# Gated trunk layer with top-k paged attention, spatial gating and linear recurrence

A Trainium2 kernel in Tile, and a series of changes to it. Each change is traced through the code, then its result is given.

The kernel streams weight tiles through SBUF, splits each tile of `wall` into a high and a low float32r part, and multiplies them on TensorE against split activations. Each call of `product` ends in `tasks.run()`, which advances a tick counter and resumes the generators (`post_v`, `top_k`, `sample` and others) due at that tick; a `yield n` puts the rest of a generator n ticks later in the issue order. Large tiles share six slots of tag "big", short-lived rows share twelve slots of tag "w", and PSUM tiles rotate under three tags. Keys and values of the paged caches are fetched by `gather` into `S["gk"]` and `S["gv"]`, one pair of heads at a time. The framework records which instruction reads and writes each tile and places the semaphore waits; a slot is reused only after every accessor of its tile has finished.

## The inputs

The reference program's inputs, by name, type and shape:

~~~text
x_prompt: float32 [1, 256, 2048]
x_sample: float32 [8, 1, 2048]
c_prompt: float32 [1, 2048]
c_sample: float32 [8, 2048]
cache_k: float32 [1, 20, 128, 4, 128]
cache_v: float32 [1, 20, 128, 4, 128]
cache_kidx: float32 [1, 20, 128, 64]
state_conv: float32 [1, 8, 3, 2048]
state_h: float32 [1, 8, 2048]
page_table: int32 [8, 2]
w_mod: float32 [1, 2048, 6144]
b_mod: float32 [1, 6144]
g_pre: float32 [1, 2048]
w_in: float32 [1, 2048, 22608]
g_v: float32 [1, 2048]
w_s: float32 [1, 8, 128, 128]
b_s: float32 [1, 8, 128]
w_conv: float32 [1, 4, 2048]
b_conv: float32 [1, 2048]
w_rg_a: float32 [1, 16, 128, 128]
b_rg_a: float32 [1, 2048]
w_rg_x: float32 [1, 16, 128, 128]
b_rg_x: float32 [1, 2048]
lam: float32 [1, 2048]
w_pa: float32 [1, 2048, 2048]
w_pb: float32 [1, 2048, 2048]
w_pc: float32 [1, 2048, 2048]
w_out: float32 [1, 2048, 2048]
g_post: float32 [1, 2048]
~~~

## The kernel

This version passes the check below. Parts that the changes do not touch are left out, as marked.

~~~python
from collections import defaultdict
from contextlib import ExitStack
import concourse.bass as bass
import concourse.tile as tile
from concourse import mybir
from concourse._compat import with_exitstack
F32 = mybir.dt.float32
F32R = mybir.dt.float32r
I32 = mybir.dt.int32
AF = mybir.ActivationFunctionType
OP = mybir.AluOpType
PSUM = bass.MemoryType.PSUM
P = 128
D = 2048
KB = D // P
NP = 256
NS = 8
T = NP + NS
PAGES = 2
N_PHYS = 20
KEYS = 257
EPS = 1e-6
FILL = -3.0e38
TAKEN = -3.4e38
MASKED = -1.0e30
TOPK = 64
SCALE = 128.0 ** -0.5
U, VA, ZA, XB, ZB, Q, K, V, QI, KI, WI, ZC, GM = (
    0, 2048, 4096, 6144, 8192, 10240, 12288, 12800, 13312, 14336, 14400, 14416, 16464)
ORDER = [("ki", 0)]
# ... lines 31 to 37 left out
EARLY = 32
PIECES = [(0, 1), (1, 1), (2, 2), (4, 4), (8, 4), (12, 4)]
GATES = [(0, 8), (8, 8)]
NRAW = 6
AHEAD = 2
NEAR = 60
CUT = 2
MOD_BY = 22
def _mods():
    out, off = [], 0
    for width in [256 * nk for _, nk in PIECES] + [128 * nk for _, nk in GATES]:
        per = max(1, 1024 // width)
        out.append([])
        for k in range(0, KB, per):
            out[-1].append((width, list(range(k, k + per)), off))
            off += width * per * P
    return out
MODS = _mods()
def _stream():
    items, n = [("m", 0, i) for i in range(len(MODS[0]))], 0
    for q, (k0, nk) in enumerate(PIECES):
        ms = [("m", q + 1, i) for i in range(len(MODS[q + 1]))] if q + 1 < len(PIECES) else []
        done = 0
        for j in range(0, EARLY, 8 // nk):
# ... lines 62 to 75 left out
STREAM = _stream()
C_GPRE, C_GV, C_GPOST, C_BMOD, C_BCONV, C_WCONV, C_BA, C_BX, C_LAM, C_SH, C_SC, C_END = (
    0, 16, 32, 48, 96, 112, 176, 192, 208, 224, 352, 736)
class Tasks:
    def __init__(self):
        self.at = defaultdict(list)
        self.now = 0
    def spawn(self, gen, delay=1):
        self.at[self.now + delay].append(gen)
    def run(self):
        for gen in self.at.pop(self.now, []):
            d = next(gen, None)
            if d is not None:
                self.at[self.now + d].append(gen)
        self.now += 1
    def drain(self):
        while self.at:
            self.run()
@with_exitstack
def trunk_kernel(ctx: ExitStack, tc: tile.TileContext, a: dict, o: dict):
    nc = tc.nc
    act, dve, pool, pe, sp = nc.scalar, nc.vector, nc.gpsimd, nc.tensor, nc.sync
    const = ctx.enter_context(tc.tile_pool(name="const", bufs=1))
    big = ctx.enter_context(tc.tile_pool(name="big", bufs=6))
    wpool = ctx.enter_context(tc.tile_pool(name="wpool", bufs=1))
    work = ctx.enter_context(tc.tile_pool(name="work", bufs=1))
    ps = ctx.enter_context(tc.tile_pool(name="ps", bufs=1, space=PSUM))
    phase = ExitStack()
    ctx.enter_context(tc.manual_schedule())
    def slot(name, dt=F32, shape=(P, KB, T)):
        return big.tile(list(shape), dt, name=name, tag="big")
    def w(name, n=T, dt=F32):
        return work.tile([P, n], dt, name=name, tag="w", bufs=12)
    def acc(name):
        return ps.tile([P, 512], F32, name=name, tag="acc", bufs=3)
    def pss(name):
        return ps.tile([P, 512], F32, name=name, tag="s", bufs=3)
    def pst(name):
        return ps.tile([P, 512], F32, name=name, tag="t", bufs=2)
    copy = lambda out, x, scale=1.0: act.activation(out, x, AF.Copy, scale=scale)
    mul = lambda out, x, y: dve.tensor_tensor(out, x, y, OP.mult)
    add = lambda out, x, y: dve.tensor_tensor(out, x, y, OP.add)
# ... lines 118 to 120 left out
    ct = const.tile([P, KB, 9], F32, name="ct")
    sp.dma_start(ct.rearrange("p k r -> p (k r)"), a["cT"])
    par = const.tile([P, C_END], F32, name="par")
    cpad = const.tile([P, KB, 32], F32, name="cpad")
    pool.memset(cpad, 0.0)
    ones = const.tile([P, P], F32, name="ones")
# ... lines 127 to 132 left out
    ident = const.tile([P, P], F32, name="ident")
    dve.tensor_scalar(ident, jp, 0.0, None, op0=OP.is_equal)
    def prm(c, k, n=1):
        return par[:, c + k:c + k + n]
    mA = const.tile([P, KB, 9], F32, name="mA")
    mB = const.tile([P, KB, 9], F32, name="mB")
    mG = const.tile([P, KB, 9], F32, name="mG")
    bsc1 = const.tile([P, KB], F32, name="bsc1")
    hb = const.tile([P, 2 * KB], F32, name="hb")
    sqacc = const.tile([P, T], F32, name="sqacc")
    vsr = const.tile([P, KB, NS], F32, name="vsr")
    rowc = const.tile([P, 16], F32, name="rowc")
    xs = const.tile([P, KB, NS], F32, name="xs")
    st = par[:, C_SC:C_END].rearrange("p (k j b) -> p k j b", k=KB, j=3)
    h0 = par[:, C_SH:C_SC].rearrange("p (k b) -> p k b", k=KB)
    tch = w("tch")
    ctf = ct.rearrange("p k r -> p (k r)")
    act.activation(tch[:, :KB * 9], ctf, AF.Tanh, scale=0.5)
    stt(ctf, tch[:, :KB * 9], 1.0, ctf, OP.add, OP.mult)
    dve.tensor_scalar(cpad[:, :, 0:9], ct, 0.5, None, op0=OP.mult)
    cp = phase.enter_context(tc.tile_pool(name="attn", bufs=1))
    def ctile(name, shape, dt=F32, bufs=1):
        return cp.tile(list(shape), dt, name=name, tag=name, bufs=bufs)
    pti = ctile("pti", [P, 16], I32)
    sp.dma_start(pti, bass.AP(tensor=a["pt"].tensor, offset=0, ap=[[0, P], [1, 16]]))
    pages = [nc.values_load(pti[0:1, i:i + 1], engines=[mybir.EngineType.SP], min_val=0, max_val=N_PHYS - 1,
                            skip_runtime_bounds_check_because="a page table holds pages of the caches")
             for i in range(NS * PAGES)]
    sli = ctile("sli", [NS, 32], I32)
    pool.iota(sli.rearrange("p (c s h) -> p c s h", c=4, s=2), pattern=[[-2, 4], [-1, 2], [0, 4]], base=0,
              channel_multiplier=1)
    sel = ctile("sel", [NS, 4, 32])
    dve.memset(sel, 0.0)
    dve.tensor_scalar(sel[:, :, 0:8], sli.rearrange("p (c x) -> p c x", c=4), 0.0, None, op0=OP.is_equal)
    rep = ctile("rep", [16, NS, 16])
    dve.tensor_copy(rep, ident[0:16, None, 0:16].to_broadcast([16, NS, 16]))
    blk = ctile("blk", [P, NS])
    dve.memset(blk, 1.0)
    pool.affine_select(blk, blk, [[-16, NS]], OP.is_ge, 0.0, base=0, channel_multiplier=1)
    pool.affine_select(blk, blk, [[16, NS]], OP.is_ge, 0.0, base=15, channel_multiplier=-1)
    qipad = ctile("qipad", [P, 4, 64])
    pool.memset(qipad, 0.0)
    qpad = [ctile(f"qpad{i}", [P, 4, 64]) for i in range(2)]
    ppad = [ctile(f"ppad{i}", [P, PAGES, 4, 64]) for i in range(2)]
    for x in (*qpad, *ppad):
        pool.memset(x, 0.0)
    items = STREAM
    m0 = len(MODS[0])
    RAW = {}
    S = {}
    rawx = slot("rawx", shape=(P, 4, 8 * P))
    free = [(wpool.tile([P, 8 * P], F32, name=f"raw{n}"), True) for n in range(NRAW)]
    free += [(rawx[:, n, :], False) for n in range(4)]
    lent = max(i for i, it in enumerate(items) if it[0] == "m" and it[1] < len(PIECES))
    def room(n):
        if n > lent:
            free[:] = [x for x in free if x[1]]
        return n < len(items) and len(free) > 0
    def load(i):
        it = items[i]
        RAW[i] = free.pop(0)
        r = RAW[i][0]
        if it[0] == "m":
            width, ks, off = MODS[it[1]][it[2]]
            n = width * len(ks)
            sp.dma_start(r[:, :n], bass.AP(tensor=a["wmod"].tensor, offset=off, ap=[[n, P], [1, n]]))
        else:
            sp.dma_start(r, a["wall"][it[1]])
    def used(i):
        free.append(RAW.pop(i))
        return free[-1][0]
    NEAR = 60
    SPLIT = {}
    n_split = [0]
    todo = []
    def split_plan(n=AHEAD):
        if loaded <= NEAR:
            n = min(n, 1)
        while len(SPLIT) <= n:
# ... lines 212 to 218 left out
            wh = wpool.tile([P, 8 * P], F32R, name="wh", tag="wh", bufs=AHEAD + 1)
            wl = wpool.tile([P, 8 * P], F32R, name="wl", tag="wl", bufs=AHEAD + 1)
# ... lines 221 to 223 left out
    def split_high(n=0):
        i, wh, _, c = todo[n]
        copy(wh[:, c], RAW[i][0][:, c])
    def split_low():
        i, wh, wl, c = todo.pop(0)
        sub(wl[:, c], RAW[i][0][:, c], f32(wh[:, c]))
        if c.stop == 8 * P:
            used(i)
    def split_some(n=None):
        for _ in range(len(todo) if n is None else min(n, len(todo))):
            split_high()
            split_low()
    def rstd(out, x, more=None):
        n = out.shape[1]
        v, t = w("nv")[:, 0:n], w("nt")[:, 0:n]
        dve.tensor_scalar(v, x, 1.0 / D, EPS, op0=OP.mult, op1=OP.add)
        if more is not None:
            stt(v, more, 1.0 / D, v, OP.mult, OP.add)
        act.activation(out, v, AF.Sqrt)
        dve.reciprocal(out, out)
        mul(t, out, out)
        stt(t, t, -0.5, v, OP.mult, OP.mult)
        stt(out, t, 1.5, out, OP.add, OP.mult)
# ... lines 247 to 262 left out
    for i in range(4):
        sp.dma_start(xr[:, 4 * i:4 * i + 4, :], a["xT"][:, 4 * i:4 * i + 4, :])
    loaded = 0
    while room(loaded):
        load(loaded)
        loaded += 1
        if loaded == 2:
            sp.dma_start(par[:, 0:C_SH], a["par"][:, 0:C_SH])
        if loaded == m0 + 6:
            sp.dma_start(par[:, C_SH:C_END], a["par"][:, C_SH:C_END])
    act.activation(w("warm")[:, 0:1], ones[:, 0:1], AF.Sqrt)
    sums = [sqacc, w("sqacc2")]
    for k in range(KB):
        s = w("xsq")
        act.activation(sums[k] if k < 2 else s, xr[:, k, :], AF.Square)
        if k > 1:
            add(sums[k % 2], sums[k % 2], s)
    def norm_x():
        add(sqacc, sums[0], sums[1])
        rows = rstd_rows([sqacc])
        next(rows)
        yield
        r = next(rows)
        mul(xr[:, 0, :], xr[:, 0, :], r)
        yield
        copy(sqacc, r)
        for k in range(1, KB):
            pool.tensor_tensor(xr[:, k, :], xr[:, k, :], sqacc, OP.mult)
# ... lines 291 to 296 left out
    part = [slot("part0"), slot("part1")]
    tasks = Tasks()
    MOD = {}
    done_h = set()
    def groups_of(q):
        width = MODS[q][0][0]
        groups = min(4, width // P)
        return groups, width // groups
    def mod_item(i):
# ... lines 306 to 316 left out
        if m == len(MODS[q]) - 1:
# ... lines 318 to 329 left out
            elif q < len(PIECES):
                tasks.spawn(mod_piece(q), 0)
                if q == len(PIECES) - 1:
                    gather_kix()
            else:
                tasks.spawn(mod_gate(q - len(PIECES)), 1)
    def mod_turn(q, ms):
        groups, n = groups_of(q)
        r = 32 * groups
        pt = pss("modT")
        for b in range(n // P):
            pe.transpose(pt[:, b * P:b * P + r], ms[0:r, b * P:(b + 1) * P], ident[0:r, 0:r])
        return pt[:, 0:n].rearrange("p (b g r) -> p b g r", b=n // P, g=4)
    def mod_rows(q):
        groups, n = groups_of(q)
        ms = w("ms")
        copy(ms[0:32 * groups, 0:n], MOD.pop(q)[0:32 * groups, 0:n])
        return ms
    def by_k(x, g):
        return x.rearrange("p (g b) r -> p b g r", g=g)
    def by_k1(x, g):
        b = x.shape[1] // g
        return x.rearrange("p (g b) -> p b g", g=g)[:, :, :, None].to_broadcast([P, b, g, 9])
    def mod_piece(q):
# ... lines 354 to 365 left out
        for k in range(k0, k0 + nk + 1):
            if k < k0 + nk:
                h = hs[k] = w("h_")
                x, m, b = xr[:, k, 0:NP], mA[:, k, 0:1], mB[:, k, 0:1]
                dve.tensor_scalar(h[:, 0:NP], x, m, b, op0=OP.mult, op1=OP.add)
                act.activation(hh[:, k, 0:NP], x, AF.Identity, bias=b, scale=m)
                if k == k0:
                    copy(hh[:, ks, NP:T], samples)
                    sub(hl[:, ks, NP:T], samples, f32(hh[:, ks, NP:T]))
            if k > k0:
                sub(hl[:, k - 1, 0:NP], hs[k - 1][:, 0:NP], f32(hh[:, k - 1, 0:NP]))
                done_h.add(k - 1)
            yield 1
    def mod_gate(q):
        k0, nk = GATES[q]
        ms = mod_rows(len(PIECES) + q)
        yield 1
        pt = mod_turn(len(PIECES) + q, ms)
        ks = slice(k0, k0 + nk)
        add(by_k(mG[:, ks, :], 4), pt[:, :, :, 0:9], by_k1(prm(C_BMOD, 2 * KB + k0, nk), 4))
        mul(mG[:, ks, :], mG[:, ks, :], prm(C_GPOST, k0, nk)[:, :, None].to_broadcast([P, nk, 9]))
    def gather_kix():
        kix = S["kix"] = slot("kix", shape=(P, NS, KEYS))
        for b in range(NS):
            for g in range(PAGES):
                i = b * PAGES + g
                for h in (0, 64):
                    sp.dma_start(kix[h:h + 64, b, g * P:(g + 1) * P], a["cidx"][bass.ds(pages[i] * 64, 64), :])
    kT = ctile("kT", [P, 4, T])
    vn = ctile("vn", [P, 2, 512])
    vsb = ctile("vsb", [P, 512])
    wiT = ctile("wiT", [16, T])
    kiT = ctile("kiT", [P, T])
    wn = ctile("wn", [P, 2, 16])
    wsel = ctile("wsel", [P, NS])
    score = ctile("score", [P, 384])
    bias = ctile("bias", [P, 384])
    rs = ctile("rs", [P, 2 * KEYS])
    ss, biasr = rs[0:NS, 0:KEYS], rs[:, KEYS:2 * KEYS]
    vs8 = rs[0:NS, 0:512]
    kih, kil = (ctile(name, [P, NP], F32R) for name in ("kih", "kil"))
    def at(name, n=384, bufs=4):
        return cp.tile([P, n], F32, name=name, tag="at", bufs=bufs)
    def post_ki(j, src):
        copy(wiT, src[0:16])
        copy(kiT[64:P, :], src[64:P])
        sp.dma_start(kiT[0:64, :], kiT[64:P, :])
        pool.dma_start(o["ki"], kiT[64:P, :])
        pool.tensor_copy(S["kix"][64:P, :, 256], kiT[64:P, NP:T])
        yield 1
        p = pst("wiP")
        for c in range(2):
            pe.transpose(p[:, c * 16:c * 16 + 16], wiT[:, c * P:(c + 1) * P], ident[0:16, 0:16])
        pe.matmul(p[:, 32:32 + NS], rep.rearrange("p b h -> p (b h)"), wiT[:, NP:T], start=True, stop=True,
                  skip_group_check=True)
        dve.tensor_scalar(wn.rearrange("p c h -> p (c h)"), p[:, 0:32], 1.0 / 32, None, op0=OP.mult)
        stt(wsel, p[:, 32:32 + NS], 1.0 / 32, blk, OP.mult, OP.mult)
        yield 2
        copy(kih, kiT[:, 0:NP])
        sub(kil, kiT[:, 0:NP], f32(kih))
        pool.tensor_copy(S["kix"][0:64, :, 256], kiT[0:64, NP:T])
    def post_k(j, src):
        copy(kT[:, j, :], src)
        if j == 3:
            pool.dma_start(o["k"], kT)
        return
        yield
    def post_v(j, src):
        vt = w("vt")
        copy(vt, src)
        pool.dma_start(o["v"][j], vt)
        yield 1
        p = pst("vP")
        for c in range(2):
            pe.transpose(p[:, c * P:(c + 1) * P], vt[:, c * P:(c + 1) * P], ident)
        pe.transpose(p[0:NS, 256:384], vt[:, NP:T], ident)
        dve.tensor_copy(vn[:, :, j * P:(j + 1) * P], p[:, 0:256].rearrange("p (c d) -> p c d", c=2))
        dve.tensor_copy(vs8[:, j * P:(j + 1) * P], p[0:NS, 256:384])
        if j == 3:
            yield 2
            p = pst("vsP")
            pe.matmul(p, sel.rearrange("b c r -> b (c r)"), vs8, start=True, stop=True)
            copy(vsb, p)
    def post_qi(j, src):
# ... lines 450 to 466 left out
        for e in range(2):
            r = at("relu")
            act.activation(r, lg[e][:, 0:384], AF.Relu)
            hd = 2 * j + e
            for c, (lo, hi) in enumerate(((0, P), (P, 384))):
                if hd == 0:
                    dve.tensor_scalar(score[:, lo:hi], r[:, lo:hi], wn[:, c, 0:1], None, op0=OP.mult)
                else:
                    stt(score[:, lo:hi], r[:, lo:hi], wn[:, c, hd:hd + 1], score[:, lo:hi], OP.mult, OP.add)
        if j == 7:
            tasks.spawn(top_k(), 1)
    def causal(x, fill):
        pool.affine_select(x[:, 0:P], x[:, 0:P], [[-1, P]], OP.is_ge, fill, base=0, channel_multiplier=1)
        pool.affine_select(x[:, P:384], x[:, P:384], [[-1, NP]], OP.is_ge, fill, base=P, channel_multiplier=1)
    def top_k():
        causal(score, FILL)
        p = pss("slP")
        for s in range(2):
            for c in range(4):
                b = 2 * c + s
                pe.matmul(p[32 * c:32 * c + 32, 0:KEYS], qipad[:, c, 32 * s:32 * s + 32], S["kix"][:, b, :],
                          start=s == 0, stop=s == 1, skip_group_check=True)
        sr = at("srelu")
        act.activation(sr[:, 0:KEYS], p[:, 0:KEYS], AF.Relu)
        yield 1
        p = pst("ssP")
        pe.matmul(p[0:NS, 0:KEYS], wsel, sr[:, 0:KEYS], start=True, stop=True)
        copy(ss, p[0:NS, 0:KEYS])
        mx = [ctile(f"mx{i}", [P, 8]) for i in range(3)]
        for r in range(TOPK // 8):
            for i, x in enumerate((score[:, P:384], score[:, 0:P])):
                dve.max(mx[i], x)
                dve.match_replace(x, mx[i], x, TAKEN)
            yield 2
        dve.tensor_scalar(bias, score, -3.35e38, MASKED, op0=OP.is_gt, op1=OP.mult)
        causal(bias, MASKED)
        S["gk"] = slot("gk", shape=(P, NS * PAGES, 2, P))
        S["gv"] = slot("gv", shape=(P, NS * PAGES, 2, P))
        gather(0, "gk")
        gather(0, "gv")
        yield 1
        for r in range(TOPK // 8):
            dve.max(mx[2][0:NS], ss)
            dve.match_replace(ss, mx[2][0:NS], ss, TAKEN)
            if r % 2:
                yield 1
        yield 2
        dve.tensor_scalar(ss, ss, -3.35e38, MASKED, op0=OP.is_gt, op1=OP.mult)
        yield 1
        p = pst("brP")
        pe.matmul(p[:, 0:KEYS], sel.rearrange("b c r -> b (c r)"), ss, start=True, stop=True)
        copy(biasr, p[:, 0:KEYS])
    def post_va(j, src):
        if j == 0:
            S["vA"] = slot("vA", shape=(P, 2, D))
        g = w("ga")
        act.activation(g, src, AF.Gelu_apprx_tanh)
        s = w("gsq")
        act.activation(s, g, AF.Square)
        if j == 0:
            pool.tensor_copy(sqacc, s)
        else:
            pool.tensor_tensor(sqacc, sqacc, s, OP.add)
        pool.tensor_copy(vsr[:, j, :], g[:, NP:T])
        yield 2
        p = pst("vaP")
# ... lines 533 to 535 left out
        if j == KB - 1:
            yield 56
            p = pst("vnP")
            for c in range(2):
                pe.matmul(p[:, c:c + 1], sqacc[:, c * P:(c + 1) * P], ones[:, 0:1], start=True, stop=True,
                          skip_group_check=True)
            pe.matmul(p[:, 2:2 + NS], ones, sqacc[:, NP:T], start=True, stop=True, skip_group_check=True)
            r = const.tile([P, 10], F32, name="vrs")
            rstd(r, p[:, 0:10])
            for c in range(2):
                yield 1
                dve.tensor_scalar(S["vA"][:, c, :], S["vA"][:, c, :], r[:, c:c + 1], None, op0=OP.mult)
            yield 1
            mul(vsr, vsr, r[:, None, 2:10].to_broadcast([P, KB, NS]))
            mul(vsr, vsr, prm(C_GV, 0, KB)[:, :, None].to_broadcast([P, KB, NS]))
            pool.dma_start(o["gv"], vsr)
    def post_q(h, src):
        n, hh4 = divmod(h, 4)
        if h == 0:
            S["oc"] = slot("oc")
        qt = w("qt")
        copy(qt, src)
        qs = qt[:, NP:T].rearrange("p (c s) -> p c s", c=4)
        for s in range(2):
            dve.tensor_copy(qpad[n % 2][:, :, 36 * s + hh4], qs[:, :, s])
        if hh4 == 3:
            tasks.spawn(sample(n), 5 if n == 2 else 3)
        yield 1
        p = pss("sP")
        pe.matmul(p[:, 0:P], qt[:, 0:P], kT[:, n, 0:P], start=True, stop=True, skip_group_check=True)
        pe.matmul(p[:, P:384], qt[:, P:NP], kT[:, n, 0:NP], start=True, stop=True, skip_group_check=True)
        yield 1
        e = at("e")
        m = softmax(e, [(p[:, 0:P], bias[:, 0:P], 0, P), (p[:, P:384], bias[:, P:384], P, 384)])
        yield 2
        p = pst("pT")
        for i in range(3):
            pe.transpose(p[:, i * P:(i + 1) * P], e[:, i * P:(i + 1) * P], ident)
        et = at("et")
        copy(et, p[:, 0:384])
        yield 2
        p = pst("oP")
        pe.matmul(p[:, 0:NP], vn[:, 0, n * P:(n + 1) * P], et[:, 0:NP], start=True, stop=False,
                  skip_group_check=True)
        pe.matmul(p[:, P:NP], vn[:, 1, n * P:(n + 1) * P], et[:, NP:384], start=False, stop=True,
                  skip_group_check=True)
        copy(S["oc"][:, h, 0:NP], p[:, 0:NP])
    def softmax(e, parts):
        m = ctile("sm", [P, 8], bufs=4)
        for i, (s, b, lo, hi) in enumerate(parts):
            dve.tensor_tensor_reduce(out=e[:, lo:hi], in0=s, in1=b, op0=OP.add, op1=OP.max, scale=1.0,
                                     scalar=FILL, accum_out=m[:, i:i + 1])
        k = len(parts)
        dve.tensor_scalar(m[:, 2:2 + k], m[:, 0:k], -SCALE, None, op0=OP.mult)
        for i, (s, b, lo, hi) in enumerate(parts):
            act.activation(e[:, lo:hi], e[:, lo:hi], AF.Exp, bias=m[:, 2 + i:3 + i], scale=SCALE,
                           accum_out=m[:, 4 + i:5 + i])
        dve.reciprocal(m[:, 6:6 + k], m[:, 4:4 + k])
        for i, (s, b, lo, hi) in enumerate(parts):
            dve.tensor_scalar(e[:, lo:hi], e[:, lo:hi], m[:, 6 + i:7 + i], None, op0=OP.mult)
    def gather(pair, what):
        c = a["ck" if what == "gk" else "cv"]
        for i in range(NS * PAGES):
            sp.dma_start(S[what][:, i].rearrange("p n x -> p (n x)"),
                         c[bass.ds(pages[i] * P, P), pair * 2 * P:(pair + 1) * 2 * P])
    def sample(n):
        gk, gv = S["gk"], S["gv"]
        h = n % 2
        yield 1
        p = pss("ssP")
        for s in range(2):
            for c in range(4):
                b = 2 * c + s
                pe.matmul(p[32 * c:32 * c + 32, 0:NP], qpad[n % 2][:, c, 32 * s:32 * s + 32],
                          gk[:, PAGES * b:PAGES * b + PAGES, h, :], start=s == 0, stop=s == 1,
                          skip_group_check=True)
        for s in range(2):
            for c in range(4):
                b = NP + 2 * c + s
                pe.matmul(p[32 * c:32 * c + 32, NP:KEYS], qpad[n % 2][:, c, 32 * s:32 * s + 32],
                          kT[:, n, b:b + 1], start=False, stop=s == 1, skip_group_check=True)
        if n == 1:
            gather(1, "gk")
        yield 1
        e = at("se")
        softmax(e, [(p[:, 0:KEYS], biasr, 0, KEYS)])
        yield 1
        p = pst("spT")
        for i in range(2):
            pe.transpose(p[:, i * P:(i + 1) * P], e[:, i * P:(i + 1) * P], ident)
        pv = p[:, 0:256].rearrange("p (g c x) -> p g c x", g=2, c=4)
        for s in range(2):
            dve.tensor_copy(ppad[n % 2][:, :, :, 36 * s:36 * s + 4], pv[:, :, :, 4 * s:4 * s + 4])
        yield 1
        p = pst("soP")
        first = True
        for s in range(2):
            for g in range(PAGES):
                for c in range(4):
                    pe.matmul(p[32 * c:32 * c + 32, 0:P], ppad[n % 2][:, g, c, 32 * s:32 * s + 32],
                              gv[:, (2 * c + s) * PAGES + g, h, :], start=first, stop=s == 1 and g == 1,
                              skip_group_check=True)
                first = False
        if n == 1:
            gather(1, "gv")
        so = at("so")
        stt(so[:, 0:P], vsb[:, n * P:(n + 1) * P], e[:, 256:257], p[:, 0:P], OP.mult, OP.add)
        yield 1
        p = pst("soT")
        pe.transpose(p[:, 0:P], so[:, 0:P], ident)
        for h in range(4):
            dve.tensor_copy(S["oc"][:, 4 * n + h, NP:T].rearrange("p (c s) -> p c s", c=4),
                            p[:, 0:P].rearrange("p (c s h) -> p c s h", c=4, s=8)[:, :, 0:2, h])
    def hi_lo(j, x, scale=1.0, pair=None):
        ah, al = pair or (S["ah"], S["al"])
        copy(ah[:, j, :], x, scale)
        if scale == 1.0:
            sub(al[:, j, :], x, f32(ah[:, j, :]))
        else:
            stt(al[:, j, :], x, scale, f32(ah[:, j, :]), OP.mult, OP.subtract)
    def operands(j):
        if j == 0:
            S["ah"] = slot("ah", F32R)
            S["al"] = slot("al", F32R)
    def silu2(src):
        t = w("tz")
        act.activation(t, src, AF.Tanh, scale=0.5)
        d = w("dz")
        stt(d, t, 1.0, src, OP.add, OP.mult)
        return d
    def post_zc(j, src):
        d = silu2(src)
        if j < 8:
            yield 8 - j
        operands(j)
        x = w("xc_")
        stt(x, S["oc"][:, j, :], 0.5, d, OP.mult, OP.mult)
        hi_lo(j, x)
    G = {}
    def post_g(j, src):
        t = G[j] = w("tg")
        act.activation(t, src, AF.Tanh, scale=0.5)
        return
        yield
    def post_pc(j, src):
        if j == 0:
            S["mg"] = slot("mg")
        stt(S["mg"][:, j, :], G.pop(j), 1.0, src, OP.add, OP.mult)
        return
        yield
    def post_pa(j, src):
        x = w("gp")
        stt(x, G.pop(j), 1.0, src, OP.add, OP.mult)
        pool.tensor_tensor(S["mg"][:, j, :], S["mg"][:, j, :], x, OP.add)
        return
        yield
    def post_g1(j, src):
        act.activation(S["tg"][:, j, :], src, AF.Tanh, scale=0.5)
        return
        yield
    def post_pb(j, src):
        if j == 0:
            S["mh"] = slot("mh", F32R)
            S["ml"] = slot("ml", F32R)
        x = w("gp")
        stt(x, S["tg"][:, j, :], 1.0, src, OP.add, OP.mult)
        add(x, x, S["mg"][:, j, :])
        hi_lo(j, x, 0.5, (S["mh"], S["ml"]))
        return
        yield
    def post_u(j, src):
        operands(j)
        g = j // 2
        gu = w("gu")
        act.activation(gu, src, AF.Gelu_apprx_tanh)
        p = pss("spP")
        for c in range(2):
            pe.matmul(p[:, c * P:(c + 1) * P], S["vA"][:, c, j * P:(j + 1) * P], S["wsT"][:, g, :], start=True,
                      stop=True, skip_group_check=True)
        yield 1
        x = w("sp")
        stt(x[:, 0:NP].rearrange("p (c i) -> p c i", c=2), p[:, 0:NP].rearrange("p (c i) -> p c i", c=2),
            prm(C_GV, j), S["bsb"][:, None, g, :].to_broadcast([P, 2, P]), OP.mult, OP.add)
        dve.tensor_scalar(x[:, NP:T], vsr[:, j, :], rowc[:, g:g + 1], rowc[:, 8 + g:9 + g], op0=OP.mult, op1=OP.add)
        mul(x, x, gu)
        G[j] = x
    def post_za(j, src):
        d = silu2(src)
        x = G.pop(j)
        stt(x, x, 0.5, d, OP.mult, OP.mult)
        hi_lo(j, x)
        return
        yield
    def post_xb(j, src):
# ... lines 730 to 733 left out
        taps = [prm(C_WCONV, i * KB + j) for i in range(4)]
        act.activation(xc[:, 0:NP], src[:, 0:NP], AF.Identity, bias=prm(C_BCONV, j), scale=taps[3])
        for i in range(3):
            stt(xc[:, 0:NP], xp[:, i:i + NP], taps[i], xc[:, 0:NP], OP.mult, OP.add)
        stt(xc[:, NP:T], src[:, NP:T], taps[3], S["cs"][:, j, :], OP.mult, OP.add)
        pool.tensor_copy(S["convo"][:, j, 0:3], xp[:, NP:NP + 3])
        pool.tensor_copy(S["convo"][:, j, 19:27], xp[:, 3 + NP:3 + T])
        yield 1
        wgh, wgl, xch, xcl = S["gate"]
# ... lines 743 to 752 left out
        tr, ti = w("tr"), w("ti")
        act.activation(tr, p[0][:, 0:T], AF.Tanh, bias=hb[:, j:j + 1], scale=0.5)
        act.activation(ti, p[1][:, 0:T], AF.Tanh, bias=hb[:, KB + j:KB + j + 1], scale=0.5)
        dve.tensor_scalar(tr, tr, 1.0, S["cl"][:, j:j + 1], op0=OP.add, op1=OP.mult)
        aa, th = w("aa"), w("th")
        act.activation(aa, tr, AF.Exp)
        act.activation(th, tr, AF.Tanh, scale=-1.0)
        stt(ti, ti, 1.0, xc, OP.add, OP.mult)
        a2 = w("a2")
        pool.tensor_tensor(a2, aa, aa, OP.mult)
        stt(th, a2, 1.0, th, OP.add, OP.mult)
        yield 1
        act.activation(th, th, AF.Sqrt, scale=0.25)
        mul(ti, ti, th)
        h = w("h")
        dve.tensor_tensor_scan(h[:, 0:NP], aa[:, 0:NP], ti[:, 0:NP], 0.0, OP.mult, OP.add)
        mul(h[:, NP:T], aa[:, NP:T], h0[:, j, :])
        add(h[:, NP:T], h[:, NP:T], ti[:, NP:T])
        pool.tensor_copy(S["hout"][:, j, :], h[:, NP - 1:T])
        yield 1
        x = w("hx")
        stt(x, h, 0.5, G.pop(j), OP.mult, OP.mult)
        hi_lo(j, x)
        if j == KB - 1:
            pool.dma_start(o["conv"], S["convo"])
            pool.dma_start(o["h"], S["hout"])
    def post_zb(j, src):
        G[j] = silu2(src)
        return
        yield
    def post_out(j, src):
        if j == 0:
            S["o"] = slot("o")
            S["x"] = slot("x", shape=(P, 2, D))
            sp.dma_start(S["x"], a["xp"].rearrange("(c p) d -> p c d", c=2))
            act.activation(w("warm")[:, 0:1], ones[:, 0:1], AF.Sqrt)
        s = sqacc if j == 0 else w("osq")
        act.activation(s, src, AF.Square)
        if 0 < j < KB - 1:
            pool.tensor_tensor(sqacc, sqacc, s, OP.add)
# ... lines 793 to 797 left out
    POST = dict(ki=post_ki, k=post_k, v=post_v, qi=post_qi, va=post_va, q=post_q, zc=post_zc, g2=post_g, pc=post_pc,
                u=post_u, za=post_za, g0=post_g, pa=post_pa, xb=post_xb, zb=post_zb, g1=post_g1, pb=post_pb,
                out=post_out)
    def start_a():
        phase.close()
        ab = phase.enter_context(tc.tile_pool(name="branches", bufs=1))
        S["wsT"] = ab.tile([P, 8, P], F32, name="wsT")
        S["bsb"] = ab.tile([P, 8, P], F32, name="bsb")
        sp.dma_start(S["wsT"], a["wsT"])
        sp.dma_start(S["bsb"].rearrange("p g i -> p (g i)"),
                     bass.AP(tensor=a["bs"].tensor, offset=0, ap=[[0, P], [1, 1024]]))
        sp.dma_start(rowc, bass.AP(tensor=a["bs"].tensor, offset=1024, ap=[[0, P], [1, 16]]))
        pool.affine_select(S["wsT"], S["wsT"], [[0, 8], [1, P]], OP.is_ge, 0.0, base=0, channel_multiplier=-1)
        S["tg"] = ab.tile([P, KB, T], F32, name="tg")
        S["xp"] = [ab.tile([P, 3 + T], F32, name=f"xp{i}") for i in range(3)]
        for x in S["xp"]:
            pool.memset(x[:, 0:3], 0.0)
        S["gate"] = [ab.tile([P, 2, P], F32R, name=f"wg{i}") for i in range(2)]
        S["gate"] += [ab.tile([P, T], F32R, name=f"xcs{i}") for i in range(2)]
        S["convo"] = ab.tile([P, KB, 27], F32, name="convo")
        S["hout"] = ab.tile([P, KB, 9], F32, name="hout")
        S["cl"] = ab.tile([P, KB], F32, name="cl")
        log_sigmoid(ab, S["cl"], prm(C_LAM, 0, KB))
        pool.tensor_copy(S["convo"][:, :, 3:19].rearrange("p k (j b) -> p k j b", j=2), st[:, :, 1:3, :])
        cs = S["cs"] = ab.tile([P, KB, NS], F32, name="cs")
        ct_ = ab.tile([P, KB, NS], F32, name="ct_")
        for i in range(3):
            x = ct_ if i else cs
            taps = prm(C_WCONV, i * KB, KB)[:, :, None].to_broadcast([P, KB, NS])
            pool.tensor_tensor(x, st[:, :, i, :], taps, OP.mult)
            y = x if i else prm(C_BCONV, 0, KB)[:, :, None].to_broadcast([P, KB, NS])
            pool.tensor_tensor(cs, cs, y, OP.add)
    def log_sigmoid(ab, out, x):
        t = [ab.tile([P, KB], F32, name=f"ls{i}") for i in range(4)]
        dve.tensor_scalar(t[0], x, -1.0, None, op0=OP.mult)
        dve.tensor_tensor(t[0], t[0], x, OP.min)
        act.activation(t[0], t[0], AF.Exp)
        dve.tensor_scalar(t[1], t[0], 2.0, None, op0=OP.add)
        dve.reciprocal(t[1], t[1])
# ... lines 837 to 846 left out
    def start_b():
        S["wrg"] = slot("wrg", shape=(P, 2, KB, P))
        sp.dma_start(S["wrg"], a["wrg"])
    BEFORE = {("pc", 8): start_a, ("pa", 2): start_b}
    RHS = dict(pc="a", pa="a", pb="a", out="m")
    ACC = {}
    def product(j, k0, nk, wh, wl):
# ... lines 854 to 858 left out
        if early or k0 == 0:
            ACC[j] = pss("acc") if early and not last and j % 4 == 3 else acc("acc")
        c = ACC[j]
        xh, xl = {None: (hh, hl), "a": (S.get("ah"), S.get("al")), "m": (S.get("mh"), S.get("ml"))}[RHS.get(kind)]
        assert RHS.get(kind) or done_h.issuperset(range(k0, k0 + nk))
        for kk in range(nk):
            k = k0 + kk
            for n, (x, y) in enumerate(((wh, xh), (wh, xl), (wl, xh))):
                pe.matmul(c[:, 0:T], x[:, kk * P:(kk + 1) * P], y[:, k, :],
                          start=n == 0 and (kk == 0 if early else k == 0),
                          stop=n == 2 and (kk == nk - 1 if early else k == KB - 1))
        if early:
            pj = part[j // KB][:, j % KB, :]
            if k0 == 0:
                (copy if j % 2 else dve.tensor_copy)(pj, c[:, 0:T])
            elif not last:
                add(pj, c[:, 0:T], pj)
            else:
                x = w("sum")
                add(x, c[:, 0:T], pj)
                tasks.spawn(POST[kind](f, x), 1)
        elif last:
            tasks.spawn(POST[kind](f, c[:, 0:T]), 1)
        tasks.run()
    for i, it in enumerate(items):
        while room(loaded):
# ... lines 885 to 888 left out
        late = it[0] == 'w' and ORDER[it[2][0][0]][0] == "zb"
        pieces = len(it[2]) if it[0] == "w" else 0
        if i >= m0 and not late:
            split_plan()
            split_some(CUT // 2 if pieces > 2 else None)
        if it[0] == "m":
            mod_item(i)
# ... lines 896 to 903 left out
        if late:
            split_plan(AHEAD - 1)
            split_some()
    tasks.drain()
    banks = {}
    def turn(c, g):
        p = banks[c, g] = (acc if len(banks) < 3 else pss if len(banks) < 5 else pst)("oT")
        for i in range(4):
            pe.transpose(p[:, i * P:(i + 1) * P], S["o"][:, 4 * g + i, c * P:(c + 1) * P], ident)
    def sums_of(p, x):
        for c in range(2):
            pe.matmul(p[:, c:c + 1], x[:, c * P:(c + 1) * P], ones[:, 0:1], start=True, stop=True,
                      skip_group_check=True)
        pe.matmul(p[:, 2:10], ones, x[:, NP:T], start=True, stop=True, skip_group_check=True)
# ... lines 918 to 927 left out
    for c, g in order:
        if (c, g) == (0, 3):
            x = S["o"][:, :, NP:T]
            mul(x, x, r[:, None, 2:10].to_broadcast([P, KB, NS]))
            add(xs, x, xs)
            sp.dma_start(o["ys"], xs)
        y = S["x"][:, c, g * 512:(g + 1) * 512]
        if (c, g) in ((1, 0), (1, 2)):
            t = yt[:, g // 2, :]
            act.activation(t, banks[c, g], AF.Copy, scale=r[:, c:c + 1])
            pool.tensor_tensor(y, y, t, OP.add)
        else:
            stt(y, banks[c, g], r[:, c:c + 1], y, OP.mult, OP.add)
        sp.dma_start(o["yp"][c * P:(c + 1) * P, g * 512:(g + 1) * 512], y)
    phase.close()
def _layout(i):
# ... lines 944 to 949 left out
    for n, (kind, j) in enumerate(ORDER):
        if kind == "ki":
            t = np.zeros((KB, P, P), np.float32)
            v = w_in.reshape(KB, P, -1)
            t[:, :, 0:16] = v[:, :, WI:WI + 16]
            t[:, :, 64:P] = v[:, :, KI:KI + 64]
        else:
            m, c = (i[mats[kind]][0], j * P) if kind in mats else (w_in, cols[kind] + j * P)
            t = m[:, c:c + P].reshape(KB, P, P)
        tiles[n] = t
# ... lines 960 to 970 left out
    def feat(x):
        return np.moveaxis(x.reshape(x.shape[:-1] + (KB, P)), -1, 0)
# ... lines 973 to 979 left out
    ins = dict(
        wall=wall.reshape(-1, P, 8 * P), wmod=wmod, par=par,
        xp=i["x_prompt"][0], xT=feat(x).transpose(0, 2, 1), cT=feat(c).transpose(0, 2, 1).reshape(P, -1),
        pt=i["page_table"].reshape(1, -1),
        ck=i["cache_k"][0].transpose(0, 3, 2, 1).reshape(-1, 4 * P),
        cv=i["cache_v"][0].reshape(-1, 4 * P),
        cidx=i["cache_kidx"][0].transpose(0, 2, 1).reshape(-1, P),
# ... lines 987 to 990 left out
OUTS = dict(yp=(NP, D), ys=(P, KB, NS), k=(P, 4, T), v=(4, P, T), ki=(64, T), conv=(P, KB, 27), h=(P, KB, 9), gv=(P, KB, NS))
def _build(nc, ins):
    a = {n: nc.dram_tensor(f"in_{n}", v.shape, mybir.dt.from_np(v.dtype), kind="ExternalInput").ap()
         for n, v in ins.items()}
    o = {n: nc.dram_tensor(f"out_{n}", s, F32, kind="ExternalOutput").ap() for n, s in OUTS.items()}
    with tile.TileContext(nc) as tc:
        trunk_kernel(tc, a, o)
# ... lines 998 to 1000 left out
    def rows(x):
        return np.ascontiguousarray(x.transpose(2, 1, 0).reshape(x.shape[2], -1))
# ... lines 1003 to 1012 left out
def kernel(**inputs):
    import numpy as np
    import concourse.bacc as bacc
    from concourse.bass_utils import run_bass_kernel_spmd
    ins = _layout({n: np.asarray(v) for n, v in inputs.items()})
    nc = bacc.Bacc("TRN2", target_bir_lowering=False, num_devices=1)
    _build(nc, ins)
    r = run_bass_kernel_spmd(nc, [{f"in_{n}": v for n, v in ins.items()}], core_ids=[0])
    return _results(r.results[0])
~~~

## The check

Each version is built for the chip and then run in the instruction-level simulator with its race detector on. The run must end, and the outputs must be finite and agree with the reference within bounds. A version can fail by a data race (a PSUM bank conflict among them), a semaphore race, a deadlock, NaN or inf, wrong values, a read of memory that it has not written, or a refusal by the build. The simulator fills memory that was never written with NaN and refuses most reads of bytes that still belong to an earlier tile. Tile gives a tile its slot at its first write; tiles of one tag take their slots in the order in which the code first writes them, while other ready work may be reordered; a deadlock over slots is found when the kernel is built.

## Change 1, to the kernel above

This one passes the check and is taken as given; a later change starts from it.

~~~diff
--- before.py
+++ after.py
@@ -433,7 +433,7 @@
     def post_v(j, src):
         vt = w("vt")
         copy(vt, src)
-        pool.dma_start(o["v"][j], vt)
+        act.dma_start(o["v"][j], vt)
         yield 1
         p = pst("vP")
         for c in range(2):
~~~

## Change 2, on top of change 1

~~~diff
--- before.py
+++ after.py
@@ -155,9 +155,6 @@
         return cp.tile(list(shape), dt, name=name, tag=name, bufs=bufs)
     pti = ctile("pti", [P, 16], I32)
     sp.dma_start(pti, bass.AP(tensor=a["pt"].tensor, offset=0, ap=[[0, P], [1, 16]]))
-    pages = [nc.values_load(pti[0:1, i:i + 1], engines=[mybir.EngineType.SP], min_val=0, max_val=N_PHYS - 1,
-                            skip_runtime_bounds_check_because="a page table holds pages of the caches")
-             for i in range(NS * PAGES)]
     sli = ctile("sli", [NS, 32], I32)
     pool.iota(sli.rearrange("p (c s h) -> p c s h", c=4, s=2), pattern=[[-2, 4], [-1, 2], [0, 4]], base=0,
               channel_multiplier=1)
@@ -385,12 +382,15 @@
         add(by_k(mG[:, ks, :], 4), pt[:, :, :, 0:9], by_k1(prm(C_BMOD, 2 * KB + k0, nk), 4))
         mul(mG[:, ks, :], mG[:, ks, :], prm(C_GPOST, k0, nk)[:, :, None].to_broadcast([P, nk, 9]))
     def gather_kix():
+        S["pages"] = nc.values_load_multi_w_load_instructions(
+            pti[0:1, :], engines=[mybir.EngineType.SP], min_val=0, max_val=N_PHYS - 1,
+            skip_runtime_bounds_check_because="a page table holds pages of the caches")[1]
         kix = S["kix"] = slot("kix", shape=(P, NS, KEYS))
         for b in range(NS):
             for g in range(PAGES):
                 i = b * PAGES + g
                 for h in (0, 64):
-                    sp.dma_start(kix[h:h + 64, b, g * P:(g + 1) * P], a["cidx"][bass.ds(pages[i] * 64, 64), :])
+                    sp.dma_start(kix[h:h + 64, b, g * P:(g + 1) * P], a["cidx"][bass.ds(S["pages"][i] * 64, 64), :])
     kT = ctile("kT", [P, 4, T])
     vn = ctile("vn", [P, 2, 512])
     vsb = ctile("vsb", [P, 512])
@@ -410,7 +410,7 @@
         copy(wiT, src[0:16])
         copy(kiT[64:P, :], src[64:P])
         sp.dma_start(kiT[0:64, :], kiT[64:P, :])
-        pool.dma_start(o["ki"], kiT[64:P, :])
+        act.dma_start(o["ki"], kiT[64:P, :])
         pool.tensor_copy(S["kix"][64:P, :, 256], kiT[64:P, NP:T])
         yield 1
         p = pst("wiP")
@@ -427,7 +427,7 @@
     def post_k(j, src):
         copy(kT[:, j, :], src)
         if j == 3:
-            pool.dma_start(o["k"], kT)
+            act.dma_start(o["k"], kT)
         return
         yield
     def post_v(j, src):
@@ -502,8 +502,7 @@
         causal(bias, MASKED)
         S["gk"] = slot("gk", shape=(P, NS * PAGES, 2, P))
         S["gv"] = slot("gv", shape=(P, NS * PAGES, 2, P))
-        gather(0, "gk")
-        gather(0, "gv")
+        tasks.spawn(gather(0, "gk", "gv"), 1)
         yield 1
         for r in range(TOPK // 8):
             dve.max(mx[2][0:NS], ss)
@@ -548,7 +547,7 @@
             yield 1
             mul(vsr, vsr, r[:, None, 2:10].to_broadcast([P, KB, NS]))
             mul(vsr, vsr, prm(C_GV, 0, KB)[:, :, None].to_broadcast([P, KB, NS]))
-            pool.dma_start(o["gv"], vsr)
+            sp.dma_start(o["gv"], vsr)
     def post_q(h, src):
         n, hh4 = divmod(h, 4)
         if h == 0:
@@ -593,11 +592,14 @@
         dve.reciprocal(m[:, 6:6 + k], m[:, 4:4 + k])
         for i, (s, b, lo, hi) in enumerate(parts):
             dve.tensor_scalar(e[:, lo:hi], e[:, lo:hi], m[:, 6 + i:7 + i], None, op0=OP.mult)
-    def gather(pair, what):
-        c = a["ck" if what == "gk" else "cv"]
-        for i in range(NS * PAGES):
-            sp.dma_start(S[what][:, i].rearrange("p n x -> p (n x)"),
-                         c[bass.ds(pages[i] * P, P), pair * 2 * P:(pair + 1) * 2 * P])
+    def gather(pair, *slots):
+        for what in slots:
+            c = a["ck" if what == "gk" else "cv"]
+            for i in range(NS * PAGES):
+                sp.dma_start(S[what][:, i].rearrange("p n x -> p (n x)"),
+                             c[bass.ds(S["pages"][i] * P, P), pair * 2 * P:(pair + 1) * 2 * P])
+                if i % 4 == 3:
+                    yield 1
     def sample(n):
         gk, gv = S["gk"], S["gv"]
         h = n % 2
@@ -615,7 +617,7 @@
                 pe.matmul(p[32 * c:32 * c + 32, NP:KEYS], qpad[n % 2][:, c, 32 * s:32 * s + 32],
                           kT[:, n, b:b + 1], start=False, stop=s == 1, skip_group_check=True)
         if n == 1:
-            gather(1, "gk")
+            tasks.spawn(gather(1, "gk"), 1)
         yield 1
         e = at("se")
         softmax(e, [(p[:, 0:KEYS], biasr, 0, KEYS)])
@@ -637,7 +639,7 @@
                               skip_group_check=True)
                 first = False
         if n == 1:
-            gather(1, "gv")
+            tasks.spawn(gather(1, "gv"), 1)
         so = at("so")
         stt(so[:, 0:P], vsb[:, n * P:(n + 1) * P], e[:, 256:257], p[:, 0:P], OP.mult, OP.add)
         yield 1
@@ -774,8 +776,8 @@
         stt(x, h, 0.5, G.pop(j), OP.mult, OP.mult)
         hi_lo(j, x)
         if j == KB - 1:
-            pool.dma_start(o["conv"], S["convo"])
-            pool.dma_start(o["h"], S["hout"])
+            sp.dma_start(o["conv"], S["convo"])
+            sp.dma_start(o["h"], S["hout"])
     def post_zb(j, src):
         G[j] = silu2(src)
         return
~~~

The page numbers are loaded inside `gather_kix`, `gather` becomes a generator over one or more slots that is always spawned as a task, and several output stores change queue. Two things are to be checked: whether each spawned `gather` issues all its copies between the old pair's last read and the new pair's first, and whether `S["pages"]` is loaded from `pti` before every use.

Let `top_k` form `bias` at tick b. The spawned `gather(0, "gk", "gv")` issues four copies per tick: `gk` in b+1 to b+4, `gv` in b+5 to b+8. `copy(biasr, p[:, 0:KEYS])` stays at b+8, as in the version it starts from, with the `softmax` of `sample(0)` behind it. That `softmax` comes one tick after the `gk` reads and two before the `gv` reads, so they fall at b+7 and b+10 or later. For pair 1, let `sample(1)` read `gk` at x and `gv` at x+3; the copies go out in x+1 to x+4 and x+4 to x+7. `sample(2)` has a spawn delay of 5 against 3, and heads 8 to 11 each add at least one `tasks.run()`, so it reads at x+6 and x+9 or later. Both windows hold.

`pti` is filled once, near the top. `gather_kix` sets `S["pages"]` before it makes `S["kix"]`, and `top_k` reads `S["kix"]` before it spawns any `gather`. The load reads `pti` on SP, behind a recorded wait, and SP issues every copy that uses it. Each moved store stands in the code after the writes of its tile and waits for them through the recorded read-after-write.

Verdict: it passes the check.

Result: the version passed the check.

## Change 3, on top of change 2

~~~diff
--- before.py
+++ after.py
@@ -639,7 +639,7 @@
                               skip_group_check=True)
                 first = False
         if n == 1:
-            tasks.spawn(gather(1, "gv"), 1)
+            gather(1, "gv")
         so = at("so")
         stt(so[:, 0:P], vsb[:, n * P:(n + 1) * P], e[:, 256:257], p[:, 0:P], OP.mult, OP.add)
         yield 1
@@ -776,8 +776,8 @@
         stt(x, h, 0.5, G.pop(j), OP.mult, OP.mult)
         hi_lo(j, x)
         if j == KB - 1:
-            sp.dma_start(o["conv"], S["convo"])
-            sp.dma_start(o["h"], S["hout"])
+            pool.dma_start(o["conv"], S["convo"])
+            pool.dma_start(o["h"], S["hout"])
     def post_zb(j, src):
         G[j] = silu2(src)
         return
~~~

In `sample`, `gather(1, "gv")` is called directly instead of through `tasks.spawn`, and the stores of `S["convo"]` and `S["hout"]` move from the SP queue to the Pool queue. Two things are to be checked: whether the copies of pair 1 into `S["gv"]` are issued before `sample(2)` reads it, and whether both stores follow the last writes of `S["convo"]` and `S["hout"]`.

In the version it starts from, `gather` contains `yield 1`, so a call returns a generator and runs no line of its body. `gather(1, "gv")` now stands as a bare expression in `sample`: the generator goes neither to `tasks.spawn` nor to `next`, and its 16 copies are never issued. `gather(1, "gk")` is still spawned. From there on `S["gk"]` holds pair 1, while `S["gv"]` keeps columns 0 to 255 of the value cache, pair 0.

`S["convo"]` and `S["hout"]` are stored in the last step of `post_xb` at `j == KB - 1`, after the copies into both. The recorded read-after-write puts a wait in front of each store on the Pool queue, so both are correct.

`sample(2)` and `sample(3)` use `h = n % 2`, and `gv[:, (2 * c + s) * PAGES + g, h, :]` gives them value heads 0 and 1 where heads 2 and 3 are due, under weights from the right keys. The bytes are written and finite. `S["oc"][:, 8..15, NP:T]` is wrong for all eight samples, and `post_zc` carries it on to `o["ys"]`; prompt columns use `vn` and stay right.

Verdict: it gives wrong values.

Result: the version gave wrong values.

~~~text
output 0 (1, 256, 2048): relative error 2.438e-06 (under 2e-2 is asked for); farthest at (0, 23, 375): 32.41575622558594 for 32.415550231933594
output 1 (8, 1, 2048): relative error 4.061e-01 (under 2e-2 is asked for); farthest at (5, 0, 397): 0.9746696949005127 for 35.721649169921875
output 2 (1, 1, 256, 4, 128): relative error 8.612e-07 (under 2e-2 is asked for); farthest at (0, 0, 121, 3, 67): 8.995183944702148 for 8.995163917541504
output 3 (1, 1, 256, 4, 128): relative error 8.660e-07 (under 2e-2 is asked for); farthest at (0, 0, 208, 3, 11): -7.177182674407959 for -7.177159309387207
output 4 (1, 1, 256, 64): relative error 8.670e-07 (under 2e-2 is asked for); farthest at (0, 0, 173, 27): -9.856399536132812 for -9.856377601623535
[cut]
~~~

## Change 4, on top of change 2

~~~diff
--- before.py
+++ after.py
@@ -502,7 +502,8 @@
         causal(bias, MASKED)
         S["gk"] = slot("gk", shape=(P, NS * PAGES, 2, P))
         S["gv"] = slot("gv", shape=(P, NS * PAGES, 2, P))
-        tasks.spawn(gather(0, "gk", "gv"), 1)
+        gather(0, "gk")
+        gather(0, "gv")
         yield 1
         for r in range(TOPK // 8):
             dve.max(mx[2][0:NS], ss)
@@ -547,7 +548,7 @@
             yield 1
             mul(vsr, vsr, r[:, None, 2:10].to_broadcast([P, KB, NS]))
             mul(vsr, vsr, prm(C_GV, 0, KB)[:, :, None].to_broadcast([P, KB, NS]))
-            sp.dma_start(o["gv"], vsr)
+            pool.dma_start(o["gv"], vsr)
     def post_q(h, src):
         n, hh4 = divmod(h, 4)
         if h == 0:
~~~

In `top_k`, the spawned `gather(0, "gk", "gv")` is replaced by direct calls of `gather(0, "gk")` and `gather(0, "gv")`, and the store of `vsr` moves from the SP queue to the Pool queue. Two things are to be checked: whether the store to `o["gv"]` follows the last `mul` into `vsr`, and whether `S["gk"]` and `S["gv"]` are filled for pair 0 before `sample(0)` reads them.

`vsr` is last written by two `mul` calls on VectorE, and the store to `o["gv"]` follows them in the same step of `post_va`. The recorded read-after-write makes the Pool queue wait for the second `mul`. `vsr` is a `const` tile with a slot of its own, so this store is in order.

`gather` in the version it starts from contains `yield 1`, so `gather(0, "gk")` and `gather(0, "gv")` as bare calls build two generators and drop them. None of the 32 copies is issued, and `S["gk"]` and `S["gv"]` are made by `slot` without a write. The only other fills are the spawned `gather(1, ...)` tasks, which `sample(1)` starts later.

`sample(0)` then runs its first matmuls into `ssP`, with `gk[:, PAGES * b:PAGES * b + PAGES, h, :]` as moving operand. No write of this tile precedes that read, so it meets bytes of tag "big" that still belong to an earlier tile or were never written. `gv` has the same fault, but its first read, into `soP`, comes three ticks later. On a chip the scores would be computed from foreign data.

Verdict: it reads memory that it has not written, or goes out of bounds.

Result: the version read memory that it had not written, or went out of bounds.

~~~text
RuntimeError: Attempt to read data for sbuf tensor gk_3995 (id: 356) accessed memory that's potentially conflicting with
  - kix_2473 (line 106, id: 190)
~~~
